# A change to a kernel

A Trainium2 kernel in raw Bass. Each change is traced through the code before it is run; then its result is given, and at the end why.

## The inputs

From the reference program:

~~~python
D_MODEL = 1024
BATCH = 1
SEQ = 1024
DEPTH = 4
DEC_BATCH = 8
DEC_SEQ = 1
PAST_LEN = 1024
PAGE_SIZE = 128
N_MIXERS = 3
N_LAYERS_A = (DEPTH + 2) // 3
N_LAYERS_B = (DEPTH + 1) // 3
N_LAYERS_C = DEPTH // 3
NORM_EPS = 1e-6
LN_EPS = 1e-5
A_EXPAND = 2
D_A = A_EXPAND * D_MODEL
CHUNK = 128
A_GROUPS = 4
HEAD_DIM = 64
N_HEADS = D_MODEL // HEAD_DIM
N_KV_HEADS = N_HEADS // 8
Q_PER_KV = N_HEADS // N_KV_HEADS
WINDOW = 128
ROPE_THETA = 10000.0
D_RNN = D_MODEL
C_BLOCKS = 4
C_BLOCK_W = D_RNN // C_BLOCKS
CONV_W = 4
LRU_C = 8.0
kernel_name = 'hybrid_gmlp_swa_rglru_decode_step'
~~~

The reference program's inputs, by name, type and shape:

~~~text
x_prompt: float32 [1, 1024, 1024]
x_sample: float32 [8, 1, 1024]
cache_b_k: float32 [1, 8, 128, 2, 64]
cache_b_v: float32 [1, 8, 128, 2, 64]
state_c_conv: float32 [1, 8, 3, 1024]
state_c_h: float32 [1, 8, 1024]
norm_pre: float32 [4, 1024]
norm_post: float32 [4, 1024]
a_w_in: float32 [2, 1024, 6144]
a_ln_g: float32 [2, 2048]
a_ln_b: float32 [2, 2048]
a_w_s: float32 [2, 4, 128, 128]
a_b_s: float32 [2, 4, 128]
a_w_out: float32 [2, 2048, 1024]
b_w_in: float32 [1, 1024, 2304]
b_sinks: float32 [1, 16]
b_w_out: float32 [1, 1024, 1024]
c_w_in: float32 [1, 1024, 2048]
c_conv_w: float32 [1, 4, 1024]
c_conv_b: float32 [1, 1024]
c_w_a: float32 [1, 4, 256, 256]
c_b_a: float32 [1, 1024]
c_w_x: float32 [1, 4, 256, 256]
c_b_x: float32 [1, 1024]
c_lam: float32 [1, 1024]
c_w_out: float32 [1, 1024, 1024]
~~~

## The kernel

This version passes the check below. Parts that the changes do not touch are left out, as marked.

~~~python
from contextlib import ExitStack
import numpy as np
import concourse.bass as bass
from concourse import mybir
F32 = mybir.dt.float32
F32R = mybir.dt.float32r
ALU = mybir.AluOpType
ACT = mybir.ActivationFunctionType
AX = mybir.AxisListType
P = 128
D = 1024
KT = D // P
T = 1024
NS = 8
NT = T + NS
CH = 3
CW = NT // CH
# ... lines 18 to 28 left out
LAST = KT - 3
# ... lines 30 to 42 left out
        self.unit = 0
        self.result = 0
        self.plain = 0
    def take(self, units, results, plain):
        at = self.unit, self.result, self.plain
        self.unit += units
        self.result += results
        self.plain += plain
        return at
class Signal:
    def __init__(self, sem, base):
        self.sem, self.base = sem, base
    def at(self, n):
        return self.sem, n + self.base
PER_LAYER = {
    "hi_done": (CH * KT,) * 3, "h_done": (CH * KT,) * 3, "sq_done": (CH * KT,) * 3, "sq_used": (CH,) * 3, "sq_sum": (CH,) * 3, "sq_copy": (CH,) * 3,
# ... lines 59 to 65 stand in the diff
    "g_act": (MA, 0, KT), "vout": (16, 0, 0),
    "raw_in0": (16 * 11, 0, 0), "raw_in1": (16 * 11, 0, 0), "raw_in2": (16 * 10, 0, 0), "raw_in3": (16 * 10, 0, 0),
    "wsum": (4 * A_PAIRS, 0, 0), "op_high": (N_OPS * A_PAIRS, 0, 0), "op_low": (N_OPS * A_PAIRS, 0, 0), "prod": (N_OPS * A_PAIRS, 0, 0),
    "copied": (3 * A_PAIRS, 0, 0), "comb": (4 * A_PAIRS, 0, 0), "scaled": (2 * A_PAIRS, 0, 0),
    "ug_done": (MA, 0, 0), "mixed": (MA, 0, 0), "normed": (MA, 0, 0),
    "t_scaled": (HT, 0, 0), "t_sum": (2 + 3 * HT, 0, 0), "t_high": (8, 0, 0), "t_low": (8, 0, 0),
    "v_first": (64, 0, 0), "v_out0": (48, 0, 0), "v_out1": (48, 0, 0), "v_out2": (48, 0, 0), "v_out3": (48, 0, 0),
    "v_in0": (16 * 8, 0, 0), "v_in1": (16 * 8, 0, 0), "y_out0": (16 * 8, 0, 0), "y_out1": (16 * 7, 0, 0),
    **{f"y_in{k}": (16, 0, 0) for k in range(MA - 1)},
}
def build(nc, io):
    with ExitStack() as ctx:
        def sem(name):
            return ctx.enter_context(nc.semaphore(name))
        base = (nc.sbuf_base + 31) // 32 * 32
        W_AT = base
        X_AT = W_AT + 3 * 2 * 4096
        R_AT = [X_AT + KT * TILE, X_AT + KT * TILE + MA * TILE]
        S_AT = R_AT[1] + MA * TILE
        END = nc.sbuf_usable_end
        def at(name, offset, shape, dtype=F32):
            size = 4
            for n in shape[1:]:
                size *= n
            assert offset + size <= END, (name, offset + size - END)
            return nc.alloc_sbuf_tensor_at(name, shape, dtype, offset=offset)
        small = [S_AT]
        def keep(name, shape, dtype=F32):
            size = 4
            for n in shape[1:]:
                size *= n
            o = small[0]
            small[0] += (size + 31) // 32 * 32
            return at(name, o, shape, dtype)
        w_hi = at("w_hi", W_AT, [P, W_RING, 8, P], F32R)
# ... lines 101 to 113 stand in the diff
        ln_g = keep("ln_g", [P, 2, MA])
        ln_b = keep("ln_b", [P, 2, MA])
        cvec = keep("cvec", [P, 8, KT])
        eps = keep("eps", [P, 8])
        a_at = small[0]
        v_new = keep("v_new", [P, MA, NS])
        bs_at = small[0]
        bs_bc = keep("bs_bc", [P, 4, P])
        sq_ring = at("sq_ring", a_at + 4608, [P, CH, CW])
        sq_own = at("sq_own", a_at + 2592, [P, CW])
        ps = ctx.enter_context(nc.psum_tensor("ps", [P, 8, 512], F32))
        w_loaded = [sem(f"w_loaded{j}") for j in range(W_RING)]
        w_hi_done, w_lo_done = sem("w_hi_done"), sem("w_lo_done")
        w_first, w_first_high, w_first_low = sem("w_first"), sem("w_first_high"), sem("w_first_low")
        result = sem("result")
        evac = [sem("evac0"), sem("evac1")]
        consts = sem("consts")
        setup = sem("setup")
        x_in = [[sem(f"x_in{c}_{g}") for g in range(n)] for c, n in enumerate(X_PARTS)]
        x_saved = sem("x_saved")
        x_own = [sem(f"x_own{c}") for c in range(CH)]
        gains = sem("gains")
        n_consts = 5
        c = Counts()
        class Layer:
            pass
        layers = []
        shared = {}
        for i, kind in enumerate("abca"):
# ... lines 143 to 145 left out
            H_AT, O_AT = R_AT[hreg], R_AT[1 - hreg]
            n = f"l{i}_"
            def s(name, i=i, kind=kind):
                if name not in shared:
                    shared[name] = sem(name)
                before = sum(PER_LAYER[name]["abc".index(k)] for k in "abca"[:i]) if name in PER_LAYER else 0
                return Signal(shared[name], before)
            L.squares = at(n + "squares", O_AT + (0 if i and layers[-1].kind == "a" else KT * TILE), [P, 3, NT])
            L.h_hi = at(n + "h_hi", H_AT, [P, KT, NT], F32R)
            L.h_lo = at(n + "h_lo", H_AT + KT * TILE, [P, KT, NT], F32R)
            L.hi_done, L.h_done, L.sq_done = s("hi_done"), s("h_done"), s("sq_done")
            L.sq_used, L.ssq_mm, L.root = s("sq_used"), s("ssq_mm"), s("root")
            L.sq_sum, L.sq_copy = s("sq_sum"), s("sq_copy")
            L.x_saved, L.x_back = Signal(x_saved, 16 * CH * (i - 1)), s("x_back")
            L.saved = io["xt"] if i == 0 else io["x_save"]
# ... lines 161 to 167 stand in the diff
                L.y_lo = at(n + "y_lo", O_AT, [P, MA, NT], F32R)
                L.y_hi = at(n + "y_hi", H_AT, [P, KT, NT], F32R)
                L.acc = at(n + "acc", H_AT + KT * TILE, [P, KT, NT])
                L.t_hi, L.t_lo = {}, {}
                for i_, name in enumerate(("t2", "t3", "t1")):
                    L.t_hi[name] = at(n + name + "_hi", O_AT + 4 * i_ * TILE, [P, HT, HN], F32R)
                    L.t_lo[name] = at(n + name + "_lo", O_AT + (4 * i_ + 2) * TILE, [P, HT, HN], F32R)
                L.early_v = at(n + "early_v", O_AT + 12 * TILE, [P, 4, NT])
                L.late_v = at(n + "late_v", X_AT, [P, 4, NT])
                L.first = [L.early_v[:, j, :] for j in range(2)]
                L.tmp = [[at(n + "tmp0", X_AT, [P, NT]), at(n + "tmp1", X_AT + TILE, [P, NT])],
                         [at(n + "tmp2", X_AT + 2 * TILE, [P, NT]), at(n + "tmp3", a_at + 2560, [P, NT])]]
                L.squared_mean = at(n + "squared_mean", X_AT + 2 * TILE, [P, NT])
                L.vstage = [at(n + "vstage0", X_AT + 6 * TILE, [P, NT]), at(n + "vstage1", X_AT + 3 * TILE, [P, NT])]
                L.mu = at(n + "mu", X_AT + 4 * TILE, [P, NT])
                L.rstd = at(n + "rstd", X_AT + 5 * TILE, [P, NT])
                L.vsum = at(n + "vsum", a_at + 2560, [P, NT])
# ... lines 185 to 193 left out
                sum_at = [e_at + 8192, e_at + 10240, a_at + 2560 + TILE, hi_at[0], hi_at[0] + 2048, hi_at[1]]
# ... lines 195 to 216 left out
            if kind == "b":
# ... lines 218 to 247 left out
                L.th = [at(n + "th0", o, [P, CW]), at(n + "th1", rope_at + 2 * TILE + 2080, [P, CW])]
                o += CW * 4
                assert o <= X_AT + KT * TILE
                L.sc = at(n + "sc", sq_at, [P, 2, 4, 2 * WIN])
                L.pt = at(n + "pt", a_at, [P, 2, 2, 4 * P])
# ... lines 253 to 264 left out
            if kind == "c":
# ... lines 266 to 285 left out
                L.xc_lo = [at(n + "xc_lo0", o, [P, NT], F32R), at(n + "xc_lo1", a_at, [P, NT], F32R)]
# ... lines 287 to 296 left out
                L.rc = [at(n + "rc0", o, [P, NT]), at(n + "rc1", a_at + TILE, [P, NT])]
# ... lines 298 to 304 left out
            layers.append(L)
        assert c.unit == N_UNITS
        final = sem("final")
        def psum_result(slot):
            return ps[:, 3 * slot:3 * slot + 3, 0:CW]
        def chunks(ap):
            return ap.rearrange("p (c n) -> p c n", c=CH)
# ... lines 312 to 315 left out
        def part(c):
            return slice(c * CW, (c + 1) * CW)
        def square_place(L, c, k):
            s_ = (KT * c + k) % SQ_RING
            if s_ < 9:
                return L.squares[:, s_ // CH, part(s_ % CH)]
# ... lines 322 to 324 left out
        for L in layers:
# ... lines 326 to 366 left out
        def v_tile(L, m):
            return L.early_v[:, m, :] if m < 4 else L.late_v[:, m % 4, :]
        def v_stored(L, m):
            return L.v_first.at(64) if m < 4 else L.v_out[m % 4].at(16 * (m // 4))
        def pair_tiles(L, p):
            if p < V_PAIRS:
                m = A_PLAIN + 2 * p
                return v_tile(L, m), v_tile(L, m + 1)
            return L.tmp[(p - V_PAIRS) % 2]
        def v_pair(p):
            return A_PLAIN + 2 * p, A_PLAIN + 2 * p + 1
        V_ORDER = list(range(A_PLAIN)) + [m for p in range(V_PAIRS) for m in (A_PLAIN + 2 * p + 1, A_PLAIN + 2 * p)]
        def pair_done(r, j, c):
            return 3 * r + 2 * c + j + 1
        def triple_done(L, j, c):
# ... lines 382 to 387 stand in the diff
            return L.yssq_done.at(LAST + [t for t in TRIPLE if t[0] < 2].index((j, c)) + 1)
        def emptied(j, c):
            return [t for t in TRIPLE if triple_slot(t[0]) == triple_slot(j)].index((j, c)) + 1
        STEPS = 4 * NBLK
        LATE = 30
        HALF = KT // 2
        STEP_PIECES = {0: ((2, 0, KT),), 1: ((3, 0, HALF),), 2: ((3, HALF, KT), (4, 0, KT)),
                       18: ((28, 0, HALF),), 19: ((28, HALF, KT), (29, 0, KT)), 20: ((30, 0, HALF),), 21: ((30, HALF, KT), (31, 0, KT)),
                       22: ((32, 0, HALF),), 23: ((32, HALF, KT),), 24: ((33, 0, KT), (34, 0, HALF)), 25: ((34, HALF, KT),), 26: ((35, 0, KT),)}
        def step_pieces(i):
            if i in STEP_PIECES or i > 18:
                return STEP_PIECES.get(i, ())
            return tuple((p, 0, KT) for p in range(1 + 3 * i // 2, 1 + 3 * (i + 1) // 2))
        def pieces_ended(entries):
            return [p for p, _, end in entries if end == KT]
        def late_end(i):
# ... lines 404 to 415 left out
        def _(sp):
# ... lines 417 to 542 left out
            for L, prev in zip(layers, [None] + layers):
                while u < L.u1:
# ... lines 545 to 553 left out
                    if u == L.u0 + 2 and prev is not None:
                        for c in range(CH):
                            sp.wait_ge(*prev.x_new.at(KT * c + KT))
                            sp.dma_start(io["x_save"].rearrange("k p n -> p k n")[:, :, part(c)], x[:, :, part(c)]
                                         ).then_inc(x_saved, 16)
                    if u == L.u0 + 3 and L.kind != "a":
                        if prev is not None:
                            sp.wait_ge(*L.x_saved.at(16 * CH))
                        sp.wait_ge(*L.h_done.at(CH * KT))
                        sp.wait_ge(*L.sq_done.at(CH * KT))
# ... lines 564 to 596 left out
            for c, k0, k1 in Y_GROUPS:
                ks = slice(k0, k1)
                sp.wait_ge(*layers[-1].x_new.at(KT * c + k1))
# ... lines 600 to 602 left out
        def _(pool):
            def normals(L):
                for i in range(STEPS):
# ... lines 606 to 610 left out
                    nc.gpsimd.tensor_tensor(L.rq[:, p], L.mx[:, p, 2, :], L.mx[:, p, 3, :], ALU.add)
# ... lines 612 to 617 left out
            LA, LB, LC, LZ = layers
            normals(LB)
        @block.tensor
        def _(pe):
            def product(slot, w, hi, lo, ready=None, free=None, between=None):
                for k in range(KT):
                    if ready is not None:
                        pe.wait_ge(*ready(k))
                    for ch in range(CH):
                        for t, (wt, mv) in enumerate(((w_hi, hi), (w_lo, hi), (w_hi, lo))):
                            mm = nc.tensor.matmul(ps[:, 3 * slot + ch, 0:CW], wt[:, w, k, :],
                                                  mv[:, k, ch * CW:(ch + 1) * CW],
                                                  start=(k == 0 and t == 0), stop=(k == KT - 1 and t == 2))
                    if free is not None:
                        mm.then_inc(free, 1)
                    if between is not None and k < KT - 1:
                        between(k)
                return mm
            def unit(w, slot, u, r, hi, lo, ready=None, free=None, between=None):
# ... lines 637 to 640 left out
                if free is not None:
# ... lines 642 to 644 left out
            def piece_of(slot, u, ch, hi, lo, halfway=None):
                for k in range(KT):
                    if halfway is not None and k == KT // 2:
                        halfway()
                    for t, (wt, mv) in enumerate(((w_hi, hi), (w_hi, lo), (w_lo, hi))):
                        mm = nc.tensor.matmul(ps[:, 3 * slot + ch, 0:CW], wt[:, ring(u), k, :], mv[:, k, part(ch)],
                                              start=(k == 0 and t == 0), stop=(k == KT - 1 and t == 2))
                return mm
            def unit_by_parts(u, r, hi, lo, spread=None):
                pe.wait_ge(w_lo_done, weighed(u))
                for ch in range(CH):
                    if spread is not None and ch == 1:
                        spread(2)
                    pe.wait_ge(evac[r % 2], 3 * (r // 2) - 2 + ch)
                    piece_of(r % 2, u, ch, hi, lo).then_inc(result, 1)
            def units(n, u, r, hi, lo, ready=None):
                for j in range(n):
                    unit(ring(u + j), (r + j) % 2, u + j, r + j, hi, lo, ready if j < 2 else None)
            def later_units(first, n, u, r, hi, lo):
                for j in range(2 * first, n):
                    unit(ring(u + j), (r + j) % 2, u + j, r + j, hi, lo)
# ... lines 666 to 671 stand in the diff
                nc.tensor.matmul(ps[:, 6, 0:CW], ones[:, :], rx[:, part(c)], start=False, stop=True).then_inc(L.yssq_mm.sem, 1)
            def last_triple(L, hi, lo):
                u, r = L.u1 - 3, L.r1 - 3
                def piece(j, c):
                    slot = triple_slot(j)
                    if c == 0:
                        pe.wait_ge(w_lo_done, weighed(u + j))
                    pe.wait_ge(evac[slot], 3 * (r // 2) + emptied(0, c) if j == 2 else 3 * ((r + j) // 2))
                    sum_inside = last and (j, c) == (1, 2)
                    piece_of(slot, u + j, c, hi, lo, (lambda: post(L, 1)) if sum_inside else None).then_inc(result, 1)
                last = L is layers[-1]
                for j, c in TRIPLE:
                    piece(j, c)
                    if (j, c) == (0, 1):
                        post(L, 0)
                    if (j, c) == (1, 2) and not last:
                        post(L, 1)
            def first_pair(L, prev):
                u, r = L.u0, L.r0
                def products(j, k, c):
                    for t, (wt, mv) in enumerate(((w_hi, L.h_hi), (w_lo, L.h_hi), (w_hi, L.h_lo))):
                        if t == 2:
                            pe.wait_ge(*L.h_done.at(KT * c + k + 1))
                        mm = nc.tensor.matmul(ps[:, 3 * j + c, 0:CW], wt[:, ring(u + j), k, :], mv[:, k, part(c)],
                                              start=(k == 0 and t == 0), stop=(k == KT - 1 and t == 2))
                    return mm
                def square_sum(k, c):
# ... lines 699 to 701 left out
                    if k == 3:
                        if c == 1 and prev is not None:
                            pe.wait_ge(*prev.yroot.at(CH))
                        if c == 2:
                            pe.wait_ge(*L.root.at(1))
                    for q in range(4):
                        mm = nc.tensor.matmul(ps[32 * q:32 * q + 32, 7 - c % 2, 0:CW], ones[:, 0:32], square_place(L, c, k - 3 + q),
                                              start=(k == 3), stop=(k == KT - 1))
                    mm.then_inc(*((L.sq_sum.sem, 1) if k == KT - 1 else (L.sq_used.sem, 1)))
                def spread_sum(c):
                    pe.wait_ge(*L.sq_copy.at(c + 1))
                    nc.tensor.matmul(ps[:, 7 - c % 2, 0:CW], ones[:, :], rx[:, part(c)], start=True, stop=True).then_inc(L.ssq_mm.sem, 1)
                if prev is None:
# ... lines 715 to 717 left out
                for c in range(CH):
# ... lines 719 to 721 left out
                    if c == 0:
                        for k in range(KT):
                            pe.wait_ge(*L.hi_done.at(k + 1))
                            if prev is None and k == 4:
# ... lines 726 to 734 left out
                        if prev is not None:
# ... lines 736 to 749 left out
            def layer_a(L):
# ... lines 751 to 754 left out
                pe.wait_ge(*L.root.at(CH))
                def turn(m):
                    pe.wait_ge(*L.vst.at(m + 1))
                    pe.wait_ge(*L.mixed.at(m)) if not (m == 0) else pe.wait_ge(*L.stat.at(2 * CH))
# ... lines 759 to 772 left out
                def layer_sums(c):
# ... lines 774 to 777 left out
                    nc.tensor.matmul(ps[:, 6, 0:CW], ones[:, :], L.vsum[:, part(c)], start=True, stop=True).then_inc(L.stat_mm.sem, 1)
                    nc.tensor.matmul(ps[:, 7, 0:CW], ones[:, :], ssq[:, part(c)], start=True, stop=True).then_inc(L.stat_mm.sem, 1)
# ... lines 780 to 845 left out
                units(LAST, u, r, *second, lambda k: L.y_low.at(KT + k + 1))
# ... lines 847 to 854 left out
            def layer_b(L):
                u, r = L.u0, L.r0
                pe.wait_ge(*L.vf_done.at(1))
                pe.wait_ge(*L.root.at(CH))
# ... lines 859 to 866 left out
                def piece(p, first=0, end=KT):
# ... lines 868 to 875 left out
                    for k in range(first, end):
                        for t, (wt, mv) in enumerate(((w_hi, L.h_hi), (w_hi, L.h_lo), (w_lo, L.h_hi))):
                            mm = nc.tensor.matmul(ps[:, p % 2, 0:CW], wt[:, ring(w), k, :], mv[:, k, part(ch)],
# ... lines 879 to 925 left out
                def out_part(j, ch, ks):
                    w, slot = u + 18 + j, j % 2
                    for k in ks:
                        for t, (wt, mv) in enumerate(((w_hi, L.y_hi), (w_hi, L.y_lo), (w_lo, L.y_hi))):
                            mm = nc.tensor.matmul(ps[:, 3 * slot + ch, 0:CW], wt[:, ring(w), k, :], mv[:, k, ch * CW:(ch + 1) * CW],
# ... lines 931 to 1002 left out
                later_units(1, LAST, u + 18, r + 18, L.y_hi, L.y_lo)
                last_triple(L, L.y_hi, L.y_lo)
            def layer_c(L):
# ... lines 1006 to 1011 left out
                def gate_unit(n):
# ... lines 1013 to 1016 left out
                    for q in range(4):
                        slot = (first + q) % 2
                        pe.wait_ge(evac[slot], 3 * ((first + q) // 2))
                        for i in range(2):
                            for t, (wt, mv) in enumerate(((w_hi, L.xc_hi[:, i]), (w_hi, L.xc_lo[i]), (w_lo, L.xc_hi[:, i]))):
                                for ch in range(CH):
                                    mm = nc.tensor.matmul(ps[:, 3 * slot + ch, 0:CW], wt[:, ring(u_), 2 * q + i, :],
                                                          mv[:, ch * CW:(ch + 1) * CW],
# ... lines 1025 to 1030 left out
                units(LAST, u + KT + 12, r + KT + 24, L.y_hi, L.y_lo, lambda k: L.y_lo_done.at(k + 1))
                last_triple(L, L.y_hi, L.y_lo)
            pe.wait_ge(setup, 1)
            for L, prev in zip(layers, [None] + layers):
# ... lines 1035 to 1041 left out
            post(layers[-1], 2)
        @block.scalar
        def _(act):
# ... lines 1045 to 1050 left out
            def cross(prev, L):
                def out_squares(j, c):
                    slot = triple_slot(j)
                    if prev.kind == "a":
# ... lines 1055 to 1058 left out
                        act.wait_ge(*prev.acc_done.at(LAST + TRIPLE.index((j, c)) + 1))
                        src = prev.acc[:, LAST + j, part(c)]
                    else:
                        act.wait_ge(result, triple_done(prev, j, c))
                        src = ps[:, 3 * slot + c, 0:CW]
# ... lines 1064 to 1066 left out
                    nc.scalar.activation(rx[:, part(c)] if j == 2 else sq_own[:, :], src, ACT.Square).then_inc(prev.ysq_done.sem, 1)
                    if L is None:
                        nc.scalar.activation(src, src, ACT.Copy, scale=g_post[:, prev.i, LAST + j:LAST + j + 1])
                    if prev.kind != "a":
                        nc.scalar.activation(prev.acc[:, LAST + j, part(c)], src, ACT.Copy).then_inc(evac[slot], 1)
                def inverse_root(c, sums, signal, copies=1):
                    nc.scalar.activation(rx[:, part(c)], sums, ACT.Ln, scale=1.0 / (copies * D), bias=eps[:, 0:1])
                    nc.scalar.drain()
                    nc.scalar.activation(rx[:, part(c)], rx[:, part(c)], ACT.Exp, scale=-0.5).then_inc(signal.sem, 1)
                def root_post(c):
                    act.wait_ge(*prev.yssq_mm.at(c + 1))
                    inverse_root(c, ps[:, 6, 0:CW], prev.yroot)
                def copy_sums(c):
                    act.wait_ge(*L.sq_sum.at(c + 1))
                    nc.scalar.activation(rx[:, part(c)], ps[:, 7 - c % 2, 0:CW], ACT.Copy).then_inc(L.sq_copy.sem, 1)
                def root_pre(c):
                    act.wait_ge(*L.ssq_mm.at(c + 1))
                    inverse_root(c, ps[:, 7 - c % 2, 0:CW], L.root, 32)
                def tiles(c, ks):
                    for k in ks:
                        if prev is None:
                            act.wait_ge(x_in[c][k * X_PARTS[c] // KT], 16)
                        else:
                            act.wait_ge(*prev.x_new.at(KT * c + k + 1))
# ... lines 1091 to 1096 left out
                if prev is not None:
                    nc.scalar.preload_act_table_set("natural_log_exp_and_others")
                if prev is None:
# ... lines 1100 to 1109 left out
                else:
                    def h_tiles(c, ks):
                        if L is not None:
                            tiles(c, ks)
                    def next_weight(j):
                        if L is not None:
# ... lines 1116 to 1136 left out
                    if L is not None:
# ... lines 1138 to 1141 left out
                if L is not None:
                    if prev is None:
# ... lines 1144 to 1154 left out
                    if L.kind == "a":
                        act.wait_ge(*L.h_done.at(CH * KT))
                        if L.i:
                            act.wait_ge(*L.x_saved.at(16 * CH))
# ... lines 1159 to 1165 left out
            def out_single(L, r):
                for m in range(LAST):
# ... lines 1168 to 1171 left out
                    act.wait_ge(*L.yssq_done.at(m)) if m else None
                    nc.scalar.activation(sqt[:], L.acc[:, m, :], ACT.Square).then_inc(L.ysq_done.sem, 1)
            def layer_a(L):
# ... lines 1175 to 1210 left out
                def copy_second(p):
# ... lines 1212 to 1219 left out
                    elif m == 1:
                        act.wait_ge(*L.stat_mm.at(2 * CH))
# ... lines 1222 to 1245 left out
                def read_sums(c):
                    act.wait_ge(*L.stat_mm.at(2 * c + 1))
                    nc.scalar.activation(L.mu[:, part(c)], ps[:, 6, 0:CW], ACT.Copy, scale=1.0 / DA).then_inc(L.stat.sem, 1)
                    act.wait_ge(*L.stat_mm.at(2 * c + 2))
                    nc.scalar.activation(L.rstd[:, part(c)], ps[:, 7, 0:CW], ACT.Copy, scale=1.0 / DA).then_inc(L.stat.sem, 1)
                def inverse_deviation():
                    nc.scalar.preload_act_table_set("natural_log_exp_and_others")
                    for c in range(CH):
# ... lines 1254 to 1357 left out
                for m in range(LAST):
                    w_high(L.u1 - KT + m + 2)
                    act.wait_ge(*L.acc_done.at(m + 1))
                    act.wait_ge(*L.yssq_done.at(m)) if m else None
                    nc.scalar.activation(sqt[:], L.acc[:, m, :], ACT.Square).then_inc(L.ysq_done.sem, 1)
                    if L is layers[-1]:
                        nc.scalar.activation(L.acc[:, m, :], L.acc[:, m, :], ACT.Copy, scale=g_post[:, L.i, m:m + 1])
                act.wait_ge(*L.vout.at(16))
            def layer_b(L):
# ... lines 1367 to 1451 left out
                nc.scalar.activation(layers[2].sp[:, 0], cvec[:, 7], ACT.Abs)
                nc.scalar.drain()
                nc.scalar.activation(layers[2].sp[:, 0], layers[2].sp[:, 0], ACT.Exp, scale=-1.0).then_inc(layers[2].sp_e.sem, 1)
# ... lines 1455 to 1514 left out
                    if n < 3:
                        conv_high(n + 1)
                    both(multiplier, m)
                    w_high(L.u0 + KT + 3 * n + 3)
                    silu(m)
                    y_high(m)
                silu(KT - 1)
                y_high(KT - 1)
                w_high(L.u0 + KT + 13)
                out_single(L, L.r0 + KT + 24)
            for L, prev in zip(layers, [None] + layers):
                cross(prev, L)
                (layer_a if L.kind == "a" else layer_b if L.kind == "b" else layer_c)(L)
            cross(layers[-1], None)
        @block.vector
# ... lines 1530 to 1535 stand in the diff
            dve.wait_ge(gains, 16)
            def w_low(u):
                if u < N_UNITS:
                    dve.wait_ge(w_hi_done, weighed(u))
                    V.tensor_tensor(w_lo[:, ring(u)], w_raw[:, ring(u)], w_hi[:, ring(u)], ALU.subtract
                                    ).then_inc(w_lo_done, 1)
            def token_sum(L, name, q):
                src, minus = {"t1": ("t3", "t1"), "t3": ("t2", "t3"), "t2": ("t2", "t1"), "t4": ("t4", "t2")}[name]
                if name == "t1":
                    dve.wait_ge(*L.t_scaled.at(2 * q + 2))
                    V.tensor_tensor(t_raw(name, q), t_raw(src, q), t_raw(minus, q), ALU.subtract).then_inc(L.t_sum.sem, 1)
                else:
                    def row(of):
                        k0, cols = T_PLACE[of]
                        return x[:, k0 + q, cols]
                    V.scalar_tensor_tensor(row(name), row(src), g_pre[:, L.i, HT + q:HT + q + 1], row(minus),
                                           ALU.mult, ALU.subtract).then_inc(L.t_sum.sem, 1)
            def token_sums(L, name):
                for q in range(2 if name == "t1" else HT):
                    token_sum(L, name, q)
                V.drain()
            def cross(prev, L):
                def out_add(j, c):
                    if prev.kind == "a":
                        slot = triple_slot(j)
                        dve.wait_ge(result, triple_done(prev, j, c))
                        acc = prev.acc[:, LAST + j, part(c)]
                        V.tensor_tensor(acc, ps[:, 3 * slot + c, 0:CW], acc, ALU.add)
                        V.drain().then_inc(evac[slot], 1)
                        V.drain().then_inc(prev.acc_done.sem, 1)
                def out_sum(j, c):
# ... lines 1567 to 1572 stand in the diff
                        V.scalar_tensor_tensor(L.h_lo[:, k, part(c)], x[:, k, part(c)], g_pre[:, L.i, k:k + 1], L.h_hi[:, k, part(c)],
                                               ALU.mult, ALU.subtract).then_inc(L.h_done.sem, 1)
                def tiles(c, ks):
                    for k in ks:
                        if prev is not None:
                            if k == 0:
                                dve.wait_ge(*prev.yroot.at(c + 1))
                                dve.wait_ge(*prev.x_back.at(16 * (KT - A_EARLY if prev.kind == "a" else KT)))
                            if k == 2 and prev.kind == "a":
                                dve.wait_ge(x_own[c], 16 * (prev.j + 1))
                            if k % 2 == 0:
                                acc = prev.acc[:, k:k + 2, part(c)]
                                V.tensor_tensor(acc, acc, rx[:, part(c)].rearrange("p (o n) -> p o n", o=1).to_broadcast([P, 2, CW]),
                                                ALU.mult)
                                V.drain()
                            V.scalar_tensor_tensor(x[:, k, part(c)], prev.acc[:, k, part(c)], g_post[:, prev.i, k:k + 1],
                                                   x[:, k, part(c)], ALU.mult, ALU.add).then_inc(prev.x_new.sem, 1)
                            if L is not None and k == 0:
# ... lines 1591 to 1598 left out
                def last_tiles(c, first):
                    dve.wait_ge(*prev.yroot.at(c + 1))
                    acc = prev.acc[:, first:first + 4, part(c)]
                    V.tensor_tensor(acc, acc, rx[:, part(c)].rearrange("p (o n) -> p o n", o=1).to_broadcast([P, 4, CW]), ALU.mult)
                    V.drain()
                    if first == 0:
                        dve.wait_ge(*prev.x_back.at(16 * (KT - A_EARLY)))
                        dve.wait_ge(x_own[c], 16 * (prev.j + 1))
                    step = 2 if (c, first) == (CH - 1, 4) else 4
                    for k in range(first, first + 4, step):
                        ks = slice(k, k + step)
                        V.tensor_tensor(x[:, ks, part(c)], x[:, ks, part(c)], prev.acc[:, ks, part(c)], ALU.add
                                        ).then_inc(prev.x_new.sem, step)
                def last_cross():
                    out_add(0, 0)
                    w_low(prev.u1 - 1)
                    out_sum(0, 0)
# ... lines 1616 to 1621 stand in the diff
                    out_add(0, 2)
                    out_sum(0, 2)
                    out_add(1, 1)
                    out_sum(1, 1)
                    last_tiles(0, 4)
                    out_add(2, 1)
                    out_add(1, 2)
                    last_tiles(1, 0)
                    out_sum(1, 2)
                    out_add(2, 2)
                    last_tiles(1, 4)
                    last_tiles(2, 0)
                    last_tiles(2, 4)
                def first_reads(c):
                    dve.wait_ge(*L.root.at(c + 1))
                    dve.wait_ge(result, pair_done(L.r0, 1, c))
                    for j in range(2):
                        V.tensor_tensor(L.first[j][:, part(c)], ps[:, 3 * j + c, 0:CW], rx[:, part(c)], ALU.mult).then_inc(evac[j], 1)
                if prev is None:
                    dve.wait_ge(w_first_high, 1)
                    V.tensor_tensor(w_lo[:, 0, 0:4], w_raw[:, 0, 0:4], w_hi[:, 0, 0:4], ALU.subtract).then_inc(w_first_low, 1)
                    tiles(0, range(0, 2))
                    dve.wait_ge(w_hi_done, 1)
                    V.tensor_tensor(w_lo[:, 0, 4:8], w_raw[:, 0, 4:8], w_hi[:, 0, 4:8], ALU.subtract).then_inc(w_lo_done, 1)
                    tiles(0, range(2, 4))
                    w_low(1)
                    tiles(0, range(4, KT))
                else:
                    def next_weight(j):
                        if L is not None:
                            w_low(L.u0 + j)
                    if L is None:
                        last_cross()
                        return
                    out_add(0, 0)
                    w_low(prev.u1 - 1)
                    out_sum(0, 0)
# ... lines 1659 to 1664 stand in the diff
                    out_add(0, 2)
                    tiles(0, range(2, 4))
                    out_sum(0, 2)
                    out_add(1, 1)
                    tiles(0, range(4, 6))
# ... lines 1670 to 1675 stand in the diff
                    next_weight(1)
# ... lines 1677 to 1682 stand in the diff
                tiles(2, range(KT))
                if L is not None:
                    first_reads(0)
                    first_reads(1)
                    if L.kind == "a":
                        token_sums(L, "t1")
                    first_reads(2)
                    w_low(L.u0 + 3)
                    V.drain()
            def add_up(total, part, first):
                if first:
                    V.tensor_copy(total[:], part)
                else:
                    V.tensor_tensor(total[:], total[:], part, ALU.add)
            def read(out, slot, r):
                dve.wait_ge(result, 3 * r)
                V.tensor_tensor(chunks(out), psum_result(slot), chunks(rx[:]), ALU.mult)
                V.drain().then_inc(evac[slot], 3)
            def decay_constants(L):
                dve.wait_ge(*L.sp_e.at(1))
                V.tensor_scalar(L.sp[:, 2], L.sp[:, 0], 2.0, None, ALU.add)
# ... lines 1704 to 1711 left out
                for d in (15, 13, 11, 9, 7, 5, 3, 1):
                    V.tensor_tensor(L.sp[:, 4], L.sp[:, 4], L.sp[:, 3], ALU.mult)
                    V.drain()
                    V.tensor_scalar(L.sp[:, 4], L.sp[:, 4], 1.0 / d, None, ALU.add)
# ... lines 1716 to 1721 left out
                V.scalar_tensor_tensor(L.sp[:, 1], L.sp[:, 5], 8.0, L.sp[:, 4], ALU.mult, ALU.add)
# ... lines 1723 to 1725 left out
            def yssq(L):
                for m in range(LAST):
                    w_low(L.u1 - KT + m + 2)
                    dve.wait_ge(*L.ysq_done.at(m + 1))
                    add_up(ssq, sqt[:], m == 0)
                    V.drain().then_inc(L.yssq_done.sem, 1)
                    if L.kind == "b" and m == 1:
                        decay_constants(layers[2])
            def layer_a(L):
# ... lines 1735 to 1740 left out
                def add_square(n):
                    dve.wait_ge(*L.vsq.at(n + 1))
                    add_up(ssq, sqt[:], n == 0)
# ... lines 1744 to 1751 left out
                def t_low(n):
                    dve.wait_ge(*L.t_high.at(n + 1))
                    V.tensor_tensor(t_part(L, True, *T_ORDER[n]), t_raw(*T_ORDER[n]), t_part(L, False, *T_ORDER[n]), ALU.subtract
# ... lines 1755 to 1761 left out
                def weight_sum(p, n):
# ... lines 1763 to 1773 left out
                    if n == 0:
                        V.tensor_tensor(L.wsums[w][:], two[:, 0:HT], two[:, HT:KT], ALU.add).then_inc(L.wsum.sem, 1)
                    if n == 1:
                        V.tensor_tensor(two[:, 0:HT], one[:, 0:HT], two[:, 0:HT], ALU.subtract).then_inc(L.wsum.sem, 1)
                    if n == 2:
                        V.tensor_tensor(L.wsums[w + 1][:], L.wsums[w][:], one[:, 0:HT], ALU.subtract).then_inc(L.wsum.sem, 1)
                    if n == 3:
                        V.tensor_tensor(L.wsums[w + 2][:], one[:, HT:KT], L.wsums[w + 1][:], ALU.subtract).then_inc(L.wsum.sem, 1)
                    V.drain()
                def operand_lows(s_):
                    i = s_ % N_OPS
                    dve.wait_ge(*L.op_high.at(s_ + 1))
                    V.tensor_tensor(operand_low(L, s_)[:], operand_raw(L, s_)[:], L.op_hi[i][:], ALU.subtract).then_inc(L.op_low.sem, 1)
                def combine(p, n):
                    one, two = pair_tiles(L, p)
                    dve.wait_ge(*L.prod.at(N_OPS * p + 4 + n))
                    if n == 0:
# ... lines 1791 to 1793 left out
                        V.tensor_tensor(halves(one[:, FIRST]), banks(pair_bank(p, 3)), halves(L.partial[:]), ALU.add)
                    if n == 1:
                        dve.wait_ge(*L.copied.at(3 * p + 2))
                        V.tensor_tensor(halves(two[:, SECOND]), banks(pair_bank(p, 4)), halves(two[:, SECOND]), ALU.add)
                    if n == 2:
                        dve.wait_ge(*L.copied.at(3 * p + 3))
                        V.tensor_tensor(halves(two[:, FIRST]), banks(pair_bank(p, 5)), halves(two[:, FIRST]), ALU.add)
                    if n == 3:
                        V.tensor_tensor(halves(one[:, SECOND]), banks(pair_bank(p, 6)), halves(rx[:, SECOND]), ALU.mult)
                    V.drain().then_inc(L.comb.sem, 1)
                    if n == 0:
                        V.tensor_tensor(one[:, FIRST], one[:, FIRST], rx[:, FIRST], ALU.mult)
                    if n == 2:
                        V.tensor_tensor(two[:], two[:], rx[:], ALU.mult)
# ... lines 1808 to 1815 left out
                def centred(m):
                    vs = L.vstage[m % 2]
                    dve.wait_ge(*L.v_in[m % 2].at(16 * (m // 2 + 1)))
                    V.tensor_tensor(vs[:], vs[:], L.mu[:], ALU.subtract)
# ... lines 1820 to 1824 left out
                def mixed(m):
# ... lines 1826 to 1829 left out
                    V.tensor_tensor(yt[:, 0:T].rearrange("p (a b) -> p a b", b=P),
                                    ps[:, 6:8, :].rearrange("p a (b n) -> p (a b) n", n=P),
                                    bs_bc[:, g:g + 1, :].to_broadcast([P, NBLK, P]), ALU.add)
                    V.tensor_scalar(yt[:, T:NT], vs[:, T:NT], eps[:, 4 + g:5 + g], bs_bc[:, g, 0:1], ALU.mult, ALU.add)
# ... lines 1834 to 1841 left out
                def variance(c):
# ... lines 1843 to 1848 left out
                    V.tensor_tensor(L.rstd[:, part(c)], L.rstd[:, part(c)], squared_mean, ALU.subtract)
                    V.drain()
                    V.tensor_scalar(L.rstd[:, part(c)], L.rstd[:, part(c)], 0.0, None, ALU.max).then_inc(L.var_done.sem, 1)
                def low_part(m):
                    dve.wait_ge(*L.y_high.at(m + 1))
                    early = KT <= m < KT + A_EARLY
                    V.tensor_tensor(L.y_lo[:, m, :], L.y[:, m, :], L.y_hi_x[:, m - KT, :] if early else L.y_hi[:, m % KT, :],
                                    ALU.subtract).then_inc(L.y_low.sem, 1)
# ... lines 1857 to 1887 left out
                for p in range(A_PAIRS):
                    m = p - V_PAIRS
                    for i in range(N_OPS):
# ... lines 1891 to 1923 left out
                        if m == 1 and i == 1:
                            dve.wait_ge(*L.rstd_done.at(CH))
# ... lines 1926 to 1963 left out
                for m in range(LAST):
                    w_low(L.u1 - KT + m + 2)
                    dve.wait_ge(result, 3 * (r + m + 1))
                    V.tensor_tensor(chunks(L.acc[:, m, :]), psum_result(m % 2), chunks(L.acc[:, m, :]), ALU.add)
# ... lines 1968 to 1970 left out
                    add_up(ssq, sqt[:], m == 0)
                    V.drain().then_inc(L.yssq_done.sem, 1)
            def layer_b(L):
# ... lines 1974 to 1977 left out
                def rotate(t, n):
# ... lines 1979 to 1982 left out
                    V.tensor_tensor(t, t, L.sw[:], ALU.add)
# ... lines 1984 to 1987 left out
                def rotate_part(m, ch):
# ... lines 1989 to 1994 left out
                    V.tensor_tensor(t, t, sw, ALU.add)
                    V.drain()
                    if ch == CH - 1:
# ... lines 1998 to 2026 left out
                def read_piece(p):
# ... lines 2028 to 2030 left out
                    if p >= LATE:
                        if ch == 0:
                            dve.wait_ge(*L.kout.at(16 * 6))
                        V.scalar_tensor_tensor(L.gate[:, m, part(ch)], ps[:, p % 2, 0:CW], 0.5, rx[:, part(ch)], ALU.mult, ALU.mult
                                               ).then_inc(L.piece_read.sem, 1)
                    else:
                        V.tensor_tensor((L.q if is_q else L.gate)[:, m, part(ch)], ps[:, p % 2, 0:CW], rx[:, part(ch)], ALU.mult
# ... lines 2038 to 2041 left out
                def gate_silu(p):
                    dve.wait_ge(*L.gate_th.at(p - LATE + 1))
                    g = L.gate[:, 6 + p % 2, part(piece_part(p))]
                    V.scalar_tensor_tensor(g, L.th[p % 2][:], 1.0, g, ALU.add, ALU.mult).then_inc(L.gate_done.sem, 1)
                    V.drain()
                def maxima(i):
# ... lines 2048 to 2052 left out
                    for h in range(4):
                        half, t = divmod(h, 2)
                        V.tensor_tensor_reduce(L.sc[:, p, h, :], ps[:, 2 + half, t * 2 * WIN:(t + 1) * 2 * WIN],
                                               L.mask[:, min(n, 1), :], SCALE, L.sink[:, 4 * qd + h:4 * qd + h + 1],
                                               ALU.add, ALU.max, L.mx[:, p, 0, h:h + 1])
                    V.drain()
                    V.tensor_scalar(L.mx[:, p, 1, :], L.mx[:, p, 0, :], -1.0, None, ALU.mult)
                    V.tensor_tensor(L.mx[:, p, 3, :], L.sink[:, 4 * qd:4 * qd + 4], L.mx[:, p, 0, :], ALU.subtract)
# ... lines 2061 to 2069 left out
                def lows(i):
                    qd, n = divmod(i, NBLK)
                    dve.wait_ge(*L.Hh.at(i + 1))
                    V.tensor_tensor(L.y_lo[:, 2 * qd:2 * qd + 2, cols(n)], L.gate[:, 2 * qd:2 * qd + 2, cols(n)],
                                    L.y_hi[:, 2 * qd:2 * qd + 2, cols(n)], ALU.subtract).then_inc(L.Lo.sem, 1)
# ... lines 2075 to 2087 left out
                def sample_maxima():
# ... lines 2089 to 2095 left out
                    V.tensor_tensor(L.ss[:], L.ss[:], L.sm[:, 0].rearrange("p (e o) -> p e o", o=1).to_broadcast([P, 2, W1]),
                                    ALU.subtract)
                    V.tensor_tensor(L.sm[:, 2], L.sk[:], L.sm[:, 0], ALU.subtract)
                    V.drain().then_inc(L.ssE.sem, 1)
                def sample_normals():
                    dve.wait_ge(*L.ssX.at(1))
                    V.tensor_reduce(L.sm[:, 1], L.ss[:], AX.X, ALU.add)
                    V.drain()
                    V.tensor_tensor(L.sm[:, 1], L.sm[:, 1], L.sm[:, 2], ALU.add)
# ... lines 2105 to 2134 left out
                for i in range(STEPS):
# ... lines 2136 to 2146 left out
                    for j in units_ended(i - 1) if i else []:
                        w_low(L.u0 + j + 2)
                        is_q, m = piece_tile(3 * (j - 6))
                        if is_q:
                            to_rotate += [(m, ch) for ch in range(CH)]
# ... lines 2152 to 2173 left out
                V.tensor_tensor(L.y_lo[:, :, T:NT], L.ys[:], L.y_hi[:, :, T:NT], ALU.subtract).then_inc(L.y_lo_done.sem, 1)
                lows(STEPS - 1)
                yssq(L)
            def layer_c(L):
# ... lines 2178 to 2187 left out
                def conv(m):
# ... lines 2189 to 2193 left out
                    V.tensor_scalar(out[:, 0:T], xr[:, 0:T], tap(0, m), tap(4, m), ALU.mult, ALU.add)
                    V.tensor_scalar(out[:, T:NT], st[:, 0, :], tap(0, m), tap(4, m), ALU.mult, ALU.add)
                    V.drain()
                    for t in range(1, CONV):
                        V.scalar_tensor_tensor(out[:, 0:T], xr[:, t:t + T], tap(t, m), out[:, 0:T], ALU.mult, ALU.add)
                        V.scalar_tensor_tensor(out[:, T:NT], st[:, t, :], tap(t, m), out[:, T:NT], ALU.mult, ALU.add)
                        V.drain()
                    V.drain().then_inc(L.conv_done.sem, 1)
                def decay(m):
# ... lines 2203 to 2209 left out
                    V.scalar_tensor_tensor(rc[:], L.hs[:], 1.0, rc[:], ALU.add, ALU.mult)
                    V.drain().then_inc(L.pm.sem, 1)
                def recur(m):
# ... lines 2213 to 2219 left out
                    V.tensor_tensor_scan(L.hs[:, 0:T], rt[:, 0:T], it[:, 0:T], 0.0, ALU.mult, ALU.add)
                    V.tensor_tensor(L.hs[:, T:NT], L.hs[:, T:NT], it[:, T:NT], ALU.add)
# ... lines 2222 to 2228 left out
                def low(m):
                    dve.wait_ge(*L.y_hi_done.at(m + 1))
                    V.tensor_tensor(L.y_lo[:, m, :], L.it[:, m % 2, :], L.y_hi[:, m, :], ALU.subtract)
                    V.drain().then_inc(L.y_lo_done.sem, 1)
                def conv_low(n):
                    for t in range(2):
                        dve.wait_ge(*L.xh.at(2 * n + t + 1))
                        V.tensor_tensor(L.xc_lo[t][:], L.xc[:, 2 * n + t, :], L.xc_hi[:, t, :], ALU.subtract
# ... lines 2237 to 2271 left out
            for L, prev in zip(layers, [None] + layers):
                cross(prev, L)
                (layer_a if L.kind == "a" else layer_b if L.kind == "b" else layer_c)(L)
            cross(layers[-1], None)
# ... lines 2276 to 2382 left out
~~~

## The check

Each version is built for the chip and then run in the instruction-level simulator with its race detector on. The run must end, and the outputs must be finite and agree with the reference within bounds. A version can fail by a data race, a semaphore race, a deadlock, NaN or inf, wrong values, a read of memory that it has not written, or a refusal by the build. The simulator fills memory that was never written with NaN and refuses most reads of bytes that still belong to an earlier tile. The race detector takes semaphore waits and drains, with what follows from them, as order. Queue order serves between TensorE's matmuls and transposes, except in the row-tile case below; on another engine it does not order a compute instruction's write after an earlier compute instruction's read, whatever the distance. It also counts as data races, when nothing orders them, two engines on one PSUM bank and 32-partition quadrant, reads included; two matmuls from different row tiles of one tiling mode into one bank and quadrant; and two Pool instructions in which different Q7 cores both read or both write the same 16 partitions, the cores being counted from each operand's start partition. A wait on an engine's compute instruction covers its earlier compute instructions. Most reads of SBUF or PSUM bytes last written under another tensor's name are refused, padding included.

## Change 1, to the kernel above

~~~diff
--- before.py
+++ after.py
@@ -59,7 +59,7 @@
     "ssq_mm": (CH,) * 3, "root": (CH,) * 3,
     "x_back": (16 * (KT - A_EARLY), 16 * KT, 16 * KT), "in_done": (A_PLAIN, 2 * KT + 2, KT), "act_done": (MA, KT - 2, 0), "gate_th": (0, 2 * CH, 0), "gate_done": (0, 2 * CH, 0),
     "y_hi_done": (0, 0, KT), "y_lo_done": (0, 1, KT), "y_high": (MA, 0, 0), "y_low": (MA, 0, 0), "acc_done": (LAST + 3 * CH, 0, 0), "ysq_done": (LAST + 3 * CH,) * 3,
-    "yssq_done": (LAST + 2 * CH,) * 3, "yssq_mm": (CH,) * 3, "yroot": (CH,) * 3, "x_new": (CH * KT,) * 3,
+    "yssq_done": (LAST + 2 * CH,) * 3, "yssq_mm": (CH,) * 3, "total": (CH,) * 3, "yroot": (CH,) * 3, "x_new": (CH * KT,) * 3,
     "ws_in": (64, 0, 0), "ws_done": (1, 0, 0), "vsq": (MA, 0, 0),
     "vsum_done": (2 * MA, 0, 0), "stat_mm": (2 * CH, 0, 0), "stat": (2 * CH, 0, 0), "var_done": (CH, 0, 0), "rstd_done": (CH, 0, 0), "vst": (MA, 0, 0), "vT": (MA, 0, 0),
     "vt_done": (MA, 0, 0), "mix": (MA, 0, 0), "y_done": (MA, 0, KT), "u_act": (MA, 0, 0),
@@ -101,13 +101,19 @@
         w_raw = at("w_raw", W_AT + W_RING * 4096, [P, W_RING, 8, P])
         w_lo = at("w_lo", W_AT + W_RING * 4096, [P, W_RING, 8, P], F32R)
         x = at("x", X_AT, [P, KT, NT])
+        rx_at = small[0]
         rx = keep("rx", [P, NT])
         sq_at = small[0]
         sqt = keep("sqt", [P, NT])
+        ssq_at = small[0]
         ssq = keep("ssq", [P, NT])
+        total_hi = at("total_hi", rx_at, [P, NT], F32R)
+        total_lo = at("total_lo", ssq_at, [P, NT], F32R)
         vt = at("vt", sq_at, [P, NBLK, P])
         ident = keep("ident", [P, P])
+        ones_at = small[0]
         ones = keep("ones", [P, P])
+        ones_r = at("ones_r", ones_at, [P, P], F32R)
         decay_t = keep("decay_t", [P, 6, KT])
         g_pre = keep("g_pre", [P, 4, KT])
         g_post = keep("g_post", [P, 4, KT])
@@ -161,7 +167,7 @@
             L.in_done, L.act_done = s("in_done"), s("act_done")
             L.y_hi_done, L.y_lo_done = s("y_hi_done"), s("y_lo_done")
             L.acc_done, L.ysq_done, L.yssq_done = s("acc_done"), s("ysq_done"), s("yssq_done")
-            L.yssq_mm, L.yroot, L.x_new = s("yssq_mm"), s("yroot"), s("x_new")
+            L.yssq_mm, L.total, L.yroot, L.x_new = s("yssq_mm"), s("total"), s("yroot"), s("x_new")
             if kind == "a":
                 L.u0, L.r0, L.n0 = c.take(3 * MA + 2 * KT, A_PLAIN + 2 * KT, A_PLAIN + 2 * KT)
                 L.y = at(n + "y", O_AT, [P, MA, NT])
@@ -382,6 +388,8 @@
             return 3 * (L.r1 - 3) + TRIPLE.index((j, c)) + 1
         def triple_slot(j):
             return (j + 1) % 2
+        def in_parts(L, c):
+            return c == 0 or L is not layers[-1]
         def squared(L, j, c):
             return L.ysq_done.at(LAST + TRIPLE.index((j, c)) + 1)
         def summed(L, j, c):
@@ -666,6 +674,11 @@
             def post(L, c):
                 if c:
                     pe.wait_ge(*L.yroot.at(c))
+                if in_parts(L, c):
+                    pe.wait_ge(*L.total.at(c + 1))
+                    nc.tensor.matmul(ps[:, 6, 0:CW], ones_r[:, :], total_hi[:, part(c)], start=True, stop=False)
+                    nc.tensor.matmul(ps[:, 6, 0:CW], ones_r[:, :], total_lo[:, part(c)], start=False, stop=True).then_inc(L.yssq_mm.sem, 1)
+                    return
                 pe.wait_ge(*summed(L, 1, c))
                 pe.wait_ge(*squared(L, 2, c))
                 nc.tensor.matmul(ps[:, 6, 0:CW], ones[:, :], ssq[:, part(c)], start=True, stop=False)
@@ -1530,6 +1543,8 @@
         def _(dve):
             V = nc.vector
             V.memset(ones[:], 1.0)
+            V.drain()
+            V.tensor_copy(ones_r[:], ones[:])
             V.memset(eps[:, 0:1], 1e-6)
             V.memset(eps[:, 1:2], 1e-5)
             V.drain().then_inc(setup, 1)
@@ -1567,6 +1582,14 @@
                     dve.wait_ge(*squared(prev, j, c))
                     V.tensor_tensor(ssq[:, part(c)], ssq[:, part(c)], sq_own[:, :], ALU.add).then_inc(prev.yssq_done.sem, 1)
                     V.drain()
+                def out_total(c):
+                    if in_parts(prev, c):
+                        dve.wait_ge(*squared(prev, 2, c))
+                        V.tensor_tensor(ssq[:, part(c)], ssq[:, part(c)], rx[:, part(c)], ALU.add)
+                        V.drain()
+                        V.tensor_copy(total_hi[:, part(c)], ssq[:, part(c)])
+                        V.drain()
+                        V.tensor_tensor(total_lo[:, part(c)], ssq[:, part(c)], total_hi[:, part(c)], ALU.subtract).then_inc(prev.total.sem, 1)
                 def low(c, k):
                     if L is not None:
                         dve.wait_ge(*L.hi_done.at(KT * c + k + 1))
@@ -1616,6 +1639,7 @@
                     out_add(1, 0)
                     out_sum(1, 0)
                     out_add(2, 0)
+                    out_total(0)
                     out_add(0, 1)
                     out_sum(0, 1)
                     last_tiles(0, 0)
@@ -1659,6 +1683,7 @@
                     out_add(1, 0)
                     out_sum(1, 0)
                     out_add(2, 0)
+                    out_total(0)
                     out_add(0, 1)
                     out_sum(0, 1)
                     tiles(0, range(0, 2))
@@ -1670,6 +1695,7 @@
                     out_sum(1, 1)
                     out_add(2, 1)
                     next_weight(0)
+                    out_total(1)
                     tiles(0, range(6, KT))
                     tiles(1, range(0, 2))
                     out_add(1, 2)
@@ -1677,6 +1703,7 @@
                     out_sum(1, 2)
                     out_add(2, 2)
                     tiles(1, range(2, 4))
+                    out_total(2)
                 tiles(1, range(0 if prev is None else 4, KT))
                 if L is not None:
                     w_low(L.u0 + 2)
~~~

### Trace

1. The diff, hunk by hunk.
- `PER_LAYER` gains `"total": (CH,) * 3`.
- Three aliases are added: `total_hi` (F32R) on the bytes of `rx`, `total_lo` (F32R) on the bytes of `ssq`, and `ones_r` (F32R) on the bytes of `ones`. No space is added.
- `L.total = s("total")` adds one shared semaphore.
- `in_parts(L, c)` is true for c = 0 and for every c of layers 0 to 2.
- PE `post`: a new branch waits on `total` and issues two F32R matmuls into bank 6, reading `ones_r`, `total_hi` and `total_lo`.
- DVE setup: a drain, then `V.tensor_copy(ones_r[:], ones[:])`.
- DVE `out_total(c)`: adds `rx` into `ssq`, writes `total_hi`, then writes `total_lo` and increments `total`.
- Calls: `out_total(0)` in `last_cross`; `out_total(0)`, `(1)` and `(2)` in the ordinary `cross`.

2. Counts of `total`. Layers 0, 1 and 2 each receive three increments, from the following `cross`. The bases are 0, 3, 6 and 9. `post(L, c)` waits for c + 1 + base, which gives 1, 2, 3 for layer 0 and 4, 5, 6 for layer 1. The last layer increments once, to 10, and only `post(L, 0)` waits on it, for 10. Its `post(L, 1)` and `post(L, 2)` take the old branch. All increments come from the DVE, and the counts meet.

3. Setup order on the DVE: `V.memset(ones[:], 1.0)`, `V.drain()`, `V.tensor_copy(ones_r[:], ones[:])`, two memsets of `eps`, and `V.drain().then_inc(setup, 1)`. The read after the memset is closed by the new drain. The PE has `pe.wait_ge(setup, 1)` before its layer loop, so the first read of `ones_r` is ordered after the copy. The value 1.0 is unchanged by the copy.

4. Under which name were the bytes of `ones` last written? `ones_r = at("ones_r", ones_at, [P, P], F32R)` covers all 512 bytes per partition of `ones`. After the copy the last writer of every one of those bytes is the tensor `ones_r`. The printed lines hold one write under the name `ones`, the memset, and it comes before the copy. The diff adds no later one.

5. Who still reads `ones` after setup? The diff leaves these PE lines unchanged:
- `square_sum`: `nc.tensor.matmul(ps[32 * q:32 * q + 32, 7 - c % 2, 0:CW], ones[:, 0:32], square_place(L, c, k - 3 + q), ...)`
- `spread_sum`: `ones[:, :], rx[:, part(c)]`
- `layer_sums`: `ones[:, :], L.vsum[:, part(c)]` and `ones[:, :], ssq[:, part(c)]`
- the old branch of `post`, used by the last layer for c = 1, 2.

The check refuses most reads of bytes last written under another tensor's name. Does the passing code contradict this for an F32 and F32R pair? `w_raw` and `w_lo` share bytes, as do `L.y` and `L.y_lo`. There the DVE reads the F32 name and writes the F32R name in one instruction, and the printed later readers use the F32R name: `w_lo[:, w, k, :]` in `product`, and `L.y_lo` in the output matmuls. The printed lines show no read of the F32 name after such a write except by `w_low` when a ring slot is reused, whose reload is left out, so these pairs do not resolve the case. The call sites in `first_pair` are left out. Still, the sums of squares of layer 0 feed `L.root`, on which `layer_a` waits, so `square_sum(3, 0)` of layer 0 runs early. With q = 0 it reads `ones[:, 0:32]`, 128 bytes per partition last written as `ones_r`. The wait on `setup` places this read after the copy on every schedule, and the read is refused.

6. `out_total` by hand, with NT = 1032 and CW = 344. For c = 0 the columns are 0 to 343, for c = 1 they are 344 to 687, and for c = 2 they are 688 to 1031.
- `dve.wait_ge(*squared(prev, 2, c))` covers ACT's Square into `rx[:, part(c)]` for j = 2.
- `ssq[:, part(c)]` was last written by `out_sum(1, c)`, which ends in `V.drain()` and precedes `out_total(c)` for c = 0 and c = 1 in the printed lines. For c = 2, `out_sum(1, 2)` also precedes it.
- The drain after the add orders the overwrite of the `rx` bytes as `total_hi` after the read of `rx`.
- The second drain orders the read of `total_hi` by the subtraction.
- The in-place write of `total_lo` over `ssq` has the same element positions.
- The PE's wait on `total` covers the subtraction and the earlier copy.

7. Names of `rx` and `ssq` afterwards. `inverse_root` writes `rx[:, part(c)]` from `ps[:, 6, 0:CW]` after `act.wait_ge(*prev.yssq_mm.at(c + 1))`. The second new matmul makes that increment, and a wait on an engine's compute instruction covers its earlier compute instructions. The write therefore follows the PE's read of `total_hi`, and it restores the name `rx` before `tiles` reads it behind `yroot`. `ssq` is next written whole by `add_up(ssq, sqt[:], True)`, a `tensor_copy`, which restores its name. The DVE has by then waited on `yroot.at(c + 1)` for all three parts in `tiles`, which follows from `yssq_mm`. `sq_at` aliases (`vt`, `L.sc`) spill over the `ssq` bytes as writes in later layers, downstream of the same waits. These two aliases close.

8. Can the new waits form a cycle? `post(L, 0)` is issued after piece (0, 1). It used to wait on `summed(L, 1, 0)` and `squared(L, 2, 0)`; it now needs `out_total(0)`. That call sits after `out_add(2, 0)`, which needs only the result of piece (2, 0). `post(L, 1)` follows piece (1, 2) and needs `out_total(1)`. The DVE reaches it after `tiles(0, range(4, 6))`, `out_sum(1, 1)`, `out_add(2, 1)` and `next_weight(0)`. The first needs `yroot.at(1)` from `post(L, 0)`, and the last waits on `w_hi_done` from ACT. The ACT sequence and the value of `TRIPLE` are left out. The same holds for the call site of `post(L, 2)` in the middle layers, where `out_total(2)` follows `tiles(1, range(2, 4))`. The printed lines show no cycle.

9. Legality and values. Both operands of each new matmul are F32R in SBUF, written by the DVE under F32R names. The output is 344 fp32 columns in bank 6, within one bank. `start=True` is on the first matmul only, and the second accumulates. Bank 6 keeps `pe.wait_ge(*L.yroot.at(c))` for c > 0, and for c = 0 the position in the PE stream is unchanged. The sum hi + lo restores ssq + rx to nearly fp32 precision, the same total the old pair of matmuls formed. One more semaphore is small against the 256 on the core, of which some are reserved; the full count cannot be formed from the printed lines.

10. Weighing. The counts, drains and renaming of `rx` and `ssq` close in steps 2, 6 and 7. A cycle through `next_weight(0)` is only possible, and it would come at the end of layer 0. The read of `ones` after its bytes were rewritten as `ones_r` is certain on every schedule and comes first, in `square_sum` of layer 0. The forecast is a refused read of bytes written under another tensor's name.

Verdict before the run: it reads memory that it has not written, or goes out of bounds (chance of passing: 10 in 100).

### Result

The version read memory that it had not written, or went out of bounds.

~~~text
RuntimeError: Attempt to read data for sbuf tensor ones_60 (id: 17) accessed memory that's potentially conflicting with
  - ones_r_61 (line 91, 
~~~

## Trying a fix

Steps 4 and 5 found this fault: the refused read is of `ones_60`, id 17; the conflicting tensor is `ones_r_61`, whose entry is cut after "line 91". `ones_r` needs other bytes: 3968 to 4480 past `a_at`, between `sq_own` and `sq_ring`, refilled each crossing.

~~~diff
--- before.py
+++ after.py
@@ -112,7 +112,5 @@
         vt = at("vt", sq_at, [P, NBLK, P])
         ident = keep("ident", [P, P])
-        ones_at = small[0]
         ones = keep("ones", [P, P])
-        ones_r = at("ones_r", ones_at, [P, P], F32R)
         decay_t = keep("decay_t", [P, 6, KT])
         g_pre = keep("g_pre", [P, 4, KT])
@@ -128,4 +126,5 @@
         sq_ring = at("sq_ring", a_at + 4608, [P, CH, CW])
         sq_own = at("sq_own", a_at + 2592, [P, CW])
+        ones_r = at("ones_r", a_at + 3968, [P, P], F32R)
         ps = ctx.enter_context(nc.psum_tensor("ps", [P, 8, 512], F32))
         w_loaded = [sem(f"w_loaded{j}") for j in range(W_RING)]
@@ -1544,6 +1543,4 @@
             V = nc.vector
             V.memset(ones[:], 1.0)
-            V.drain()
-            V.tensor_copy(ones_r[:], ones[:])
             V.memset(eps[:, 0:1], 1e-6)
             V.memset(eps[:, 1:2], 1e-5)
@@ -1586,4 +1583,6 @@
                     if in_parts(prev, c):
                         dve.wait_ge(*squared(prev, 2, c))
+                        if c == 0:
+                            V.tensor_copy(ones_r[:], ones[:])
                         V.tensor_tensor(ssq[:, part(c)], ssq[:, part(c)], rx[:, part(c)], ALU.add)
                         V.drain()
~~~

`ones` keeps its name, and the copy precedes the `total` increment on which `post` waits. The gap ends at 4480, below `sq_ring` at 4608, so no space is added. `squared` orders the copy after ACT and, through `result`, PE uses of the old bytes. Left-out tensors may still use the gap, and `out_total(2)` behind `tiles(1, range(2, 4))` may hide a cycle with ACT; passing is somewhat likelier than not. Chance of passing: 66 in 100.

The patched version passed the check.

The run confirms that moving `ones_r` off the bytes of `ones` ends the refusal. The new bytes are not its own: the printed `tmp3`, `vsum` and `pt` cover all of them and `xc_lo1` covers a part, so `ones_r` has to be refilled at each crossing. It is `ones_r` that ends at 4480; the gap between `sq_own` and `sq_ring` runs to 4608. Many uses of these bytes are left out, so their order against the copy rests on the passing check. The feared cycle through `out_total(2)` did not occur. The patch gives up the single setup copy: the DVE now repeats it in front of every `total` increment for c = 0. No printed place needs the same mending. The patched version was not run on a chip.

## Why change 1 failed

The check's stated rule decides the case: most reads of bytes last written under another tensor's name are refused, and this read of `ones` was, even though the value is the same. In the kernel before the change these reads were safe because the memset was the only printed writer of `ones`.

Likely only the checker objects: the copy is ordered by drains and `setup` and rewrites 1.0 in place. The patch leaves the sums as they were, so it likely quiets only the check. A chip was not run.

The trace in hindsight. Steps 4 and 5 decided it, by the right cause.

Step 7 is false for `vt` in "(`vt`, `L.sc`) spill over the `ssq` bytes". With NBLK = 8, `vt` takes 8 × 128 × 4 = 4096 bytes, inside the 4128 of `sqt`.

Naming `square_sum` as the first reader rested on left-out call sites, and the message does not confirm it.

To carry over. When a change adds a second tensor name on existing SBUF bytes and writes through it, list every remaining reader of the old name. For each read that follows the aliased write and takes in bytes that it wrote, check that a write under the old name comes between the two and covers those bytes, even when the value is unchanged.
